# A change to a kernel

A Trainium2 kernel in raw Bass. Each change is traced through the code before it is run; then its result is given, and at the end why.

## The inputs

From the reference program:

~~~python
D_MODEL = 1024
BATCH = 1
SEQ = 1024
DEPTH = 1
CHUNK = 64
Q_BLOCK = 128
HEAD_DIM = 64
N_HEADS_A = 8
N_HEADS_B = 8
IDX_HEADS = 8
IDX_DIM = 64
TOPK_MAX = 256
ROPE_DIM = HEAD_DIM // 4
ROPE_THETA = 500000.0
N_GROUPS = 4
EXPERTS_PER_GROUP = 8
N_EXPERTS = N_GROUPS * EXPERTS_PER_GROUP
TOPK_IN_GROUP = 2
D_EXPERT = 512
EXPERT_BLOCK = 128
RMS_EPS = 1e-6
NEG_INF = -1e30
ATTN_SCALE = HEAD_DIM ** -0.5
IDX_SCALE = IDX_DIM ** -0.5
W_IN_SPLITS = (N_HEADS_A * HEAD_DIM, HEAD_DIM, HEAD_DIM, IDX_HEADS * IDX_DIM, IDX_DIM, IDX_HEADS,
               N_HEADS_B * HEAD_DIM, N_HEADS_B * HEAD_DIM, N_HEADS_B * HEAD_DIM, N_HEADS_B,
               D_MODEL, D_MODEL)
W_IN_COLS = sum(W_IN_SPLITS)
kernel_name = 'hybrid_dsa_fox_hiermoe_adaln_block'
_drawn_inputs = setup_inputs
def setup_inputs(seed: int = 0) -> dict:
    key = jax.random.key(seed)
    ks = jax.random.split(key, 24)
    L, D = DEPTH, D_MODEL
    def nrm(k, shape, scale):
        return jax.random.normal(k, shape, jnp.float32) * scale
    x = nrm(ks[0], (BATCH, SEQ, D), 1.0)
    c = nrm(ks[1], (BATCH, D), 1.0)
    start = jax.random.randint(ks[2], (BATCH, 1), 0, 64, dtype=jnp.int32) * CHUNK
    positions = (start + jnp.arange(SEQ, dtype=jnp.int32)[None, :]).astype(jnp.int32)
    return {
        'x': x,
        'c': c,
        'positions': positions,
        'w_mod': nrm(ks[3], (L, D, 6 * D), D ** -0.5),
        'b_mod': nrm(ks[4], (L, 6 * D), 0.02),
        'g_mix': 1.0 + nrm(ks[5], (L, D), 0.02),
        'w_in': nrm(ks[6], (L, D, W_IN_COLS), D ** -0.5),
        'b_forget': 2.0 + nrm(ks[7], (L, N_HEADS_B), 0.5),
        'w_out_a': nrm(ks[8], (L, N_HEADS_A * HEAD_DIM, D), (N_HEADS_A * HEAD_DIM) ** -0.5),
        'w_out_b': nrm(ks[9], (L, N_HEADS_B * HEAD_DIM, D), (N_HEADS_B * HEAD_DIM) ** -0.5),
        'w_out': nrm(ks[10], (L, D, D), D ** -0.5),
        'g_ffn': 1.0 + nrm(ks[11], (L, D), 0.02),
        'w_group': nrm(ks[12], (L, D, N_GROUPS), D ** -0.5),
        'b_group': nrm(ks[13], (L, N_GROUPS), 0.01),
        'w_router': nrm(ks[14], (L, D, N_EXPERTS), D ** -0.5),
        'b_router': nrm(ks[15], (L, N_EXPERTS), 0.01),
        'w_e_gate': nrm(ks[16], (L, N_EXPERTS, D, D_EXPERT), D ** -0.5),
        'w_e_up': nrm(ks[17], (L, N_EXPERTS, D, D_EXPERT), D ** -0.5),
        'w_e_down': nrm(ks[18], (L, N_EXPERTS, D_EXPERT, D), D_EXPERT ** -0.5),
        'g_final': 1.0 + nrm(ks[19], (D,), 0.02),
    }
def setup_inputs(seed=0):
    import zlib
    import numpy as np
    out = dict(_drawn_inputs(seed))
    spreads = {}
    factors = {'b_group': 6.754, 'b_router': 4.293, 'g_final': 2.839}
    for name, (base, spread) in spreads.items():
        noise = np.random.default_rng([zlib.crc32(name.encode()), seed]).standard_normal(out[name].shape)
        drawn = base * np.exp(spread * noise) if base else spread * noise
        out[name] = __import__('jax').numpy.asarray(drawn.astype(out[name].dtype))
    for name, factor in factors.items():
        out[name] = (out[name] * factor).astype(out[name].dtype)
    return out
~~~

## The kernel

This version passes the check below. Parts that the changes do not touch are left out, as marked.

~~~python
from contextlib import ExitStack
import numpy as np
import concourse.bass as bass
from concourse import mybir
F32 = mybir.dt.float32
F32R = mybir.dt.float32r
BF16 = mybir.dt.bfloat16
F16 = mybir.dt.float16
I32 = mybir.dt.int32
ALU = mybir.AluOpType
ACT = mybir.ActivationFunctionType
AX = mybir.AxisListType
ds = bass.ds
P = 128
D = 1024
S = 1024
KT = D // P
TT = S // P
HD = 64
NH = 8
# ... lines 21 to 38 left out
BLOCKS = (S * NSEL // TB + NE + AHEAD - 1) // AHEAD * AHEAD
RUN = S // TB
MORE = 5
ROWS = BLOCKS + AHEAD
# ... lines 43 to 45 left out
U = 1024
C_QA, C_KA, C_VA, C_QI, C_KI, C_WI = 0, 512, 576, 640, 1152, 1216
C_QB, C_KB, C_VB, C_F, C_GA, C_GB = 1224, 1736, 2248, 2760, 2768, 3792
P_KI, P_WI, P_F, P_KA, P_VA, P_N = 0, 64, 72, 80, 144, 208
W_KA, W_QI, W_KI, W_F, W_N = 0, 128, 640, 712, 720
# ... lines 51 to 58 left out
LEAD = 3
# ... lines 60 to 66 stand in the diff
O_ORDER = [(1, 0), (1, 1), (1, 2), (1, 3), (0, 0), (0, 1), (0, 2), (0, 3)]
# ... lines 68 to 77 left out
SLOTS = KT + 8
SLOT_COLS = [(C_GA + m * P, C_GB + m * P) for m in range(KT)]
SLOT_COLS += [(C_QA + 2 * k * P, C_QA + (2 * k + 1) * P) for k in range(2)]
SLOT_COLS += [(C_QB + p * P, C_KB + p * P) for p in range(PAIRS)]
# ... lines 82 to 90 stand in the diff
GROUP_AT = [0]
# ... lines 92 to 95 left out
class Tally:
    def __init__(self, sem):
        self.sem, self.n, self.i, self.per, self.n0 = sem, 0, None, 0, 0
    def up(self, ins, by=1):
# ... lines 100 to 102 left out
    def now(self):
        return self.n if self.i is None else self.i * self.per + self.n
# ... lines 105 to 110 left out
def build(nc, x, c, positions, w_mod, b_mod, g_mix, w_in, b_forget, w_out_a, w_out_b, w_out, g_ffn,
          w_group, b_group, w_router, b_router, w_e_gate, w_e_up, w_e_down, g_final, out):
    w_in_v = w_in[0].rearrange("(t p) n -> p t n", p=P)
    w_mod_v = w_mod[0].rearrange("(t p) n -> p t n", p=P)
    x_v = x[0].rearrange("(t p) d -> t p d", p=P)
# ... lines 116 to 122 left out
    with ExitStack() as ctx:
        def sb(name, shape, dt=F32):
            return ctx.enter_context(nc.sbuf_tensor(name, shape, dt))
        def sem(name):
            return ctx.enter_context(nc.semaphore(name))
        ident = sb("ident", [P, P])
        upper = sb("upper", [P, P])
        ones = sb("ones", [P, P])
# ... lines 131 to 144 left out
        def at(u, n, shape=None):
            a = arena[:, int(u * U):int(u * U) + n]
            if shape is not None:
                names = " ".join(f"a{k}" for k in range(len(shape)))
                a = a.rearrange(f"p ({names}) -> p {names}", **{f"a{k}": s for k, s in enumerate(shape)})
            return a
# ... lines 151 to 159 left out
        ps = ctx.enter_context(nc.psum_tensor("ps", [P, 8, 512], F32))
# ... lines 161 to 168 left out
        sil = sm(KT)
        bg = sm(24)
        bmod, gmix = bg[:, 0:16], bg[:, 16:24]
        a1 = sm(KT)
        sh1 = sm(KT)
        ssq = sm(TT)
        rstd = sm(TT)
        wi = sm(TT * NH, [TT, NH])
# ... lines 177 to 180 left out
        h_lo4, h_hi4 = ([fr(u + 4 * half, 4 * U, [4, KT, P]) for half in range(2)] for u in (0, 16))
        h_lo, h_hi = ([h4[t // 4][:, t % 4] for t in range(TT)] for h4 in (h_lo4, h_hi4))
# ... lines 183 to 194 stand in the diff
        qiT = at(24, 4 * U, [4, S])
        kT = at(28, 2 * U, [2, S])
        va = at(50.5, 512, [TT, HD])
        relu = [at(30, U), at(31, U), at(35, U)]
        qtm = [at(32, 512, [NH, HD]), at(32.5, 512, [NH, HD])]
        ktm = [at(33, 256, [2, P]), at(33.5, 256, [2, P])]
# ... lines 201 to 210 left out
        pos = sm(TT)
# ... lines 212 to 234 left out
        bias = [[at(u, U) for u in s] for s in ((34, 35), (0, 1))]
# ... lines 236 to 286 left out
        ib, iq, part, trash = dsp(ROWS), dsp(P), dsp(1), dsp(1)
# ... lines 288 to 395 left out
        qa_rope = sem("qa_rope")
# ... lines 397 to 403 stand in the diff
        pool_chain = sem("pool_chain")
        dve_chain = sem("dve_chain")
        silu_e = sem("silu_e")
        sil_ok = sem("sil_ok")
        p_in = sem("p_in")
        mrow_ps = sem("mrow_ps")
        mrow_ok = sem("mrow_ok")
# ... lines 411 to 414 left out
        acc_ok = sem("acc_ok")
        modp_ok = sem("modp_ok")
        mod1_ok = sem("mod1_ok")
        xt_ps = sem("xt_ps")
        xt_act = sem("xt_act")
        xt_dve = sem("xt_dve")
        ang_ok = sem("ang_ok")
        sin_ok = sem("sin_ok")
        ip_ps = sem("ip_ps")
        q_copied = sem("q_copied")
# ... lines 425 to 427 left out
        it_copied = sem("it_copied")
# ... lines 429 to 432 left out
        cum_sb = sem("cum_sb")
# ... lines 434 to 437 left out
        N_IU = NSB * NH
        block = ctx.enter_context(nc.Block())
# ... lines 440 to 473 stand in the diff
            def bias_rows(p):
                for z in range(2):
                    sp.dma_start(bias[p % 2][z], cum_d[2 * p + z:2 * p + z + 1, :].to_broadcast([P, S])).then_inc(row_in[p % 2], 16)
            def gate_store(m, j):
                sp.dma_start(gate_d[j * KT + m], stage[j]).then_inc(gate_out[j], 16)
            for j in range(2):
# ... lines 480 to 486 stand in the diff
                sp.wait_ge(gate_ps, 4 + 2 * s)
# ... lines 488 to 504 stand in the diff
                slot_load(s + 2)
            for p, s in enumerate(QK_SLOTS):
                sp.wait_ge(raw_ps, 2 * p + 2)
                if s + 2 < SLOTS:
# ... lines 509 to 515 left out
            for j in range(4):
                sp.dma_start(acc[2 + j], mod_d[j:j + 1, :].to_broadcast([P, D])).then_inc(mod_out, 16)
            sp.dma_start(gffn, g_ffn[0:1, :].to_broadcast([P, D])).then_inc(mod_out, 16)
# ... lines 519 to 523 left out
            def gates_back(u):
                m, half = u % KT, u // KT
                for g in range(2):
                    sp.dma_start(gates[u % 4][:, g, :], gate_d[g * KT + m][:, half * 512:half * 512 + 512]).then_inc(gate_in[u % 4], 16)
            def weights_out(n):
                for k in range(2):
                    kts = slice(4 * k, 4 * k + 4)
# ... lines 531 to 604 left out
            def link(ins):
                pool.wait_ge(pool_chain, chain.up(ins))
# ... lines 607 to 704 left out
        def _(act):
            act.wait_ge(mrow_ps, 1)
            act.activation(sil, ps[:, 7, 16:16 + KT], ACT.Exp, scale=-1.0).then_inc(silu_e, 1)
            def square(t):
                act.wait_ge(x_in[t], 16)
# ... lines 710 to 735 stand in the diff
            act.wait_ge(consts, 3)
            def project_out(t):
                act.wait_ge(ip_ps, t + 1)
                if t >= 2:
# ... lines 740 to 746 stand in the diff
                act.activation(q_rows[:, 0:512 - W_QI], first[:, W_QI:512], ACT.Copy).then_inc(q_copied, 1)
# ... lines 748 to 756 stand in the diff
            def high_slot(s, j):
# ... lines 758 to 765 stand in the diff
                    n = 2 * k + z
                    e = min(a + 512, WB[B0 + n // NH])
                    act.wait_ge(rel_ps, 2 * c + z + 1)
                    if n == 2:
                        act.wait_ge(k_spread, TT)
                        act.wait_ge(rope_ok, TT)
# ... lines 772 to 785 stand in the diff
            def gate(m, j):
                k = 2 * (m - 1) + j
                act.wait_ge(gate_ps, 4 + k + 1)
# ... lines 789 to 795 stand in the diff
                if q == 0:
                    act.wait_ge(mod_out, 16)
                act.activation(atm[q].rearrange("p h d -> p (h d)"), ps[:, QA_BANKS[q % 8], 0:256], ACT.Copy).then_inc(qa_tm, 1)
            def qa_turned(r):
                act.wait_ge(qat_ps, r + 1)
                t = 2 * r % TT
                act.activation(qaT[r // 4][:, :, t * P:(t + 2) * P], ps[:, 4 + r % 2, :].rearrange("p (j m) -> p j m", j=2), ACT.Copy).then_inc(qat_ok, 1)
            def raw_out(p, j):
                k = 2 * p + j
                act.wait_ge(raw_ps, k + 1)
                act.activation(raw[p][j], ps[:, 2 * (k % 2):2 * (k % 2) + 2, :].rearrange("p a n -> p (a n)"), ACT.Copy,
                               scale=float(HD ** -0.5) if j == 1 else 1.0).then_inc(raw_ok, 1)
            def v_out(v):
                act.wait_ge(v_ps, v + 1)
                k, a = v // 4, v % 4
                act.activation(vall[:, 2 * k:2 * k + 2, 2 * a:2 * a + 2, :].rearrange("q p t n -> q t p n"),
                               ps[:, 4 + a, :].rearrange("q (t p n) -> q t p n", t=2, p=2), ACT.Copy).then_inc(v_ok, 1)
            def exps(n):
                b = UNITS[n][2]
                for z in range(2):
                    buf, u = lg[n % 4][z][:, 0:WB[b]], 2 * (n % TT) + z
                    act.wait_ge(lg_done, 2 * n + z + 1)
                    act.activation(buf, buf, ACT.Exp, bias=nmax[:, u:u + 1], scale=-1.0, accum_out=rs[:, u:u + 1]).then_inc(p_done, 1)
# ... lines 819 to 963 left out
            for t in range(TT):
                act.wait_ge(x_in[t], 48)
# ... lines 966 to 971 left out
        def _(pe):
# ... lines 973 to 1033 stand in the diff
                blk, pair = B0 + 2 * k // NH, k % PAIRS
# ... lines 1035 to 1057 stand in the diff
                return pe.matmul(out, w_l, a_h, start=False, stop=last)
            def by_tokens(s, j, kt, bank, half):
                cols = slice(kt * P, (kt + 1) * P)
                return three_products(ps[:, bank, :].rearrange("p (t n) -> p t n", t=4), slot_hi(s, j)[:, cols], slot_lo(s, j)[:, cols],
                                      h_hi4[half][:, :, kt, :], h_lo4[half][:, :, kt, :], kt == 0, kt == KT - 1)
# ... lines 1063 to 1068 left out
            def piece(g, kt):
                j, half = g // 2, g % 2
                if kt == 0:
                    pe.wait_ge(slot_rest, j + 1)
                    pe.wait_ge(h_rest, 4 * half + 4)
                    if g == 0:
                        pe.wait_ge(it_copied, 2 * TT)
# ... lines 1076 to 1080 left out
            for c in range(2, len(CHUNKS)):
                index_scores(c)
                if c in PIECE_AFTER:
                    r = PIECE_AFTER.index(c)
                    for kt in range(r % 2 * 4, r % 2 * 4 + 4):
# ... lines 1086 to 1096 stand in the diff
            def gate(m, j):
# ... lines 1098 to 1101 left out
                for kt in range(KT):
                    for half in range(2):
                        x = by_tokens(m, j, kt, 2 * (k % 3) + half, half)
                x.then_inc(gate_ps, 1)
# ... lines 1106 to 1123 stand in the diff
                    pe.wait_ge(qa_tm, q - 7)
# ... lines 1125 to 1340 left out
            def expert(e, c, i, before):
                first = 0 if before is None else pe.value_load(run_at[0:1, ds(e, 1)], min_val=1, max_val=BLOCKS)
# ... lines 1343 to 1368 left out
        def _(dve):
            chain = Tally(dve_chain)
# ... lines 1371 to 1378 stand in the diff
                for t in range(KT):
                    m = dve.scalar_tensor_tensor(a, w[:, t, :], sil[:, t:t + 1], a, ALU.mult, ALU.add)
# ... lines 1381 to 1399 stand in the diff
            def mean(t):
                dve.wait_ge(ssq_ok, t + 1)
                dve.tensor_scalar(ssq[:, t:t + 1], ssq[:, t:t + 1], 1.0 / D, EPS, ALU.mult, ALU.add).then_inc(ms_ok, 1)
            dve.wait_ge(mrow_ps, 1)
            dve.wait_ge(silu_e, 1)
# ... lines 1405 to 1439 stand in the diff
            magic = float(1.5 * 2 ** 23)
# ... lines 1441 to 1446 left out
            link(dve.scalar_tensor_tensor(angr, angk, -p2, angr, ALU.mult, ALU.add))
# ... lines 1448 to 1453 stand in the diff
                dve.tensor_tensor(h_lo[t], hT[t], h_hi[t].bitcast(F32), ALU.subtract).then_inc(h_rest, 1)
# ... lines 1455 to 1458 left out
            link(dve.tensor_tensor(cos2[:, :, 1, :], cos2[:, :, 0, :], cos2[:, :, 0, :], ALU.mult))
# ... lines 1460 to 1466 stand in the diff
                tq, tk = rt[t % 2], rk[t % 2]
# ... lines 1468 to 1471 left out
                chain.up(dve.tensor_tensor(tq[:, 0], q, cs.to_broadcast([P, NH, ROPE]), ALU.mult))
# ... lines 1473 to 1484 left out
                m.then_inc(rope_ok, 1)
# ... lines 1486 to 1495 stand in the diff
                chain.up(dve.memset(fx[:, 0, :], 0.0))
# ... lines 1497 to 1502 left out
            def running_out():
                dve.wait_ge(cum_ps, 1)
                dve.tensor_copy(cum.rearrange("p a b -> p (a b)"), ps[:, 6, 0:TT * NH]).then_inc(cum_sb, 1)
            def running_turned_out():
                dve.wait_ge(cum_ps, 2)
                cps = ps[0:NH, 6:8, :].rearrange("p a b -> p (a b)")
                dve.tensor_scalar(cumT[0:NH, :], cps, -1.0, None, ALU.mult).then_inc(cum_sb, 1)
            for n in range(N_IU):
# ... lines 1511 to 1516 left out
                else:
                    dve.wait_ge(score_ok, n)
# ... lines 1519 to 1524 stand in the diff
# ... lines 1525 to 1528 left out
            dve.wait_ge(dve_chain, chain.now())
            scb = [sc[:, MOFF[b]:MOFF[b] + WB[b]] for b in range(B0, TT)]
            def count_block(op, thr, b):
                if b >= 2:
                    dve.wait_ge(dve_chain, chain.now() - 1)
                chain.up(dve.tensor_scalar(junk[b % 2][:, 0:WB[B0 + b]], scb[b], thr(b), None, op, ALU.add,
                                           accum_out=cnt[:, b:b + 1]))
            def count(op, thr):
                for b in range(NSB):
                    count_block(op, thr, b)
                dve.wait_ge(dve_chain, chain.now())
# ... lines 1540 to 1562 left out
            root = float(HD ** -0.5)
# ... lines 1564 to 1596 left out
            def signs_back():
# ... lines 1598 to 1600 left out
                dve.wait_ge(dve_chain, chain.now())
# ... lines 1602 to 1622 left out
# ... lines 1623 to 1629 stand in the diff
                while k < len(steps) and (at_cost + steps[k][0] / 2) * sum(room.values()) <= at_room * sum(c for c, _ in steps):
# ... lines 1631 to 1634 left out
# ... lines 1635 to 1646 stand in the diff
                for step in parts[s][:early]:
                    step()
# ... lines 1649 to 1654 stand in the diff
# ... lines 1655 to 1903 left out
~~~

## The check

Each version is built for the chip and then run in the instruction-level simulator with its race detector on. The run must end, and the outputs must be finite and agree with the reference within bounds. A version can fail by a data race, a semaphore race, a deadlock, NaN or inf, wrong values, a read of memory that it has not written, or a refusal by the build. The simulator fills memory that was never written with NaN and refuses most reads of bytes that still belong to an earlier tile.

## Change 1, to the kernel above

~~~diff
--- before.py
+++ after.py
@@ -60,7 +60,9 @@
 SCORE_PAIRS = (TT - TOPK // P) * NH // 2
 CHUNKS = [(k, a) for k in range(SCORE_PAIRS) for a in range(0, (TOPK // P + 2 * k // NH + 1) * P, 512)]
 LAST_CHUNK = {k: c for c, (k, a) in enumerate(CHUNKS)}
-CHUNK_BANKS = ((0, 2), (1, 3), (4, 5))
+CHUNK_BANKS = ((4, 5), (0, 1), (2, 3))
+PARTS = 4
+EARLY_TILES = 3
 PIECE_AFTER = (4, 8, 14, 20, 25, 30, 34, 37)
 BITS = 31
 N_G = NT * KT
@@ -82,9 +84,12 @@
 SLOT_COLS += [(C_VB + 2 * k * P, C_VB + (2 * k + 1) * P) for k in range(2)]
 N_GATES = 4 + 2 * (KT - 1)
 QA_BANKS = (6, 7, 4, 5, 0, 1, 2, 3)
-MOD_ROWS = {(1, 0): (0, 1), (1, 1): (2, 3), (2, 0): (4, 5), (6, 0): (6, 7)}
-CUM_AT, CUM_TURNED_AT = 2, 4
+MOD_ROWS = {(1, 0): (0, 1), (1, 1): (2, 3), (3, 0): (4,), (4, 0): (5,), (6, 0): (6,), (6, 1): (7,)}
+MOD_AT = {2: 8, 3: 9, 4: 10, 5: 11}
+CUM_AT, CUM_TURNED_AT = 1, 4
 PT = 8
+XT_TURNED = TT // 2 + 1 + TT
+XT_DONE = XT_TURNED + 2 + 3 * (PARTS - 1)
 def key_groups(n):
     b = UNITS[n][2]
     return [range(k, min(k + 2, b + 1)) for k in range(0, b + 1, 2)]
@@ -183,12 +188,13 @@
         hT4 = [q[:].rearrange("p (t k n) -> p t k n", t=4, k=KT) for q in plain_quads]
         hT = [hT4[t // 4][:, t % 4] for t in range(TT)]
         xs = at(37, 8 * U, [TT, D])
-        mod1 = [at(u, 4 * U, [KT // 2, 1024]) for u in (16, 21, 25, 30)]
+        mod1 = [at(u, 4 * U, [KT, 512]) for u in (16, 21, 25, 30)]
         wcat = at(8, KT * W_N, [KT, W_N])
         rows_c, rows_bg, rows_f = at(14, P), at(14.125, P), at(14.375, P)
         rows_p = at(14.25, P).bitcast(I32)
         sq_out = [at(45 + z, U) for z in range(2)]
-        mrow = [at(47 + z / 2, 512) for z in range(2)]
+        mrow = at(47, 512)
+        part_sums = [at(49 + i / 2, 512) for i in range(PARTS)]
         acc = [at(49, U), at(50, U)] + [at(45 + j, U) for j in range(4)]
         mod2 = [at(37, 4 * U, [KT, 512]), at(41, 4 * U, [KT, 512])]
         mod2_last = at(24, 4 * U, [KT, 512])
@@ -397,7 +403,7 @@
         c_in = sem("c_in")
         x_in = [sem(f"x_in{t}") for t in range(TT)]
         mod_in = [sem(f"mod_in{k}") for k in range(4)]
-        wi_in = [sem(f"wi_in{k}") for k in range(2)]
+        wf_in = sem("wf_in")
         stand = sem("stand")
         consts = sem("consts")
         freq_ok = sem("freq_ok")
@@ -440,34 +446,41 @@
         @block.sync
         def _(sp):
             sp.dma_start(rows_c[0:KT, :], c.rearrange("o (t p) -> (o t) p", p=P)).then_inc(c_in, 16)
-            for t in range(TT):
+            for t in range(TT // 2):
                 sp.dma_start(xs[:, t, :], x_v[t]).then_inc(x_in[t], 16)
             sp.dma_start(rows_bg[0:16, :], b_mod[0, 0:2 * D].rearrange("(t p) -> t p", p=P)).then_inc(p_in, 16)
             sp.dma_start(rows_bg[16:24, :], g_mix[0].rearrange("(t p) -> t p", p=P)).then_inc(p_in, 16)
             sp.dma_start(rows_p[0:TT, :], positions[0].rearrange("(t p) -> t p", p=P)).then_inc(p_in, 16)
             sp.dma_start(bfb, b_forget[0:1, :].to_broadcast([P, NH])).then_inc(p_in, 16)
-            for k in range(4):
-                sp.dma_start(mod1[k], w_mod_v[:, k % 2 * 4:k % 2 * 4 + 4, k // 2 * D:(k // 2 + 1) * D]).then_inc(mod_in[k], 16)
-            for k in range(2):
-                kts = slice(4 * k, 4 * k + 4)
-                sp.dma_start(wcat[:, kts, 0:W_F], w_in_v[:, kts, C_KA:C_KA + W_F]).then_inc(wi_in[k], 16)
-            sp.dma_start(wcat[:, :, W_F:W_N], w_in_v[:, :, C_F:C_F + NH], allow_slow_non_contiguous=True).then_inc(wi_in[1], 16)
+            def mod_part(i):
+                for j in range(2):
+                    sp.dma_start(mod1[i][:, :, j * 256:(j + 1) * 256], w_mod_v[:, :, j * D + i * 256:j * D + (i + 1) * 256]).then_inc(mod_in[i], 16)
+            def wcat_part(i):
+                kts = slice(2 * i, 2 * i + 2)
+                sp.dma_start(wcat[:, kts, 0:W_F], w_in_v[:, kts, C_KA:C_KA + W_F]).then_inc(mod_in[i], 16)
+            wcat_part(0)
+            mod_part(0)
+            for t in range(TT // 2, TT):
+                sp.dma_start(xs[:, t, :], x_v[t]).then_inc(x_in[t], 16)
+            sp.dma_start(wcat[:, :, W_F:W_N], w_in_v[:, :, C_F:C_F + NH], allow_slow_non_contiguous=True).then_inc(wf_in, 16)
+            for i in range(1, PARTS):
+                wcat_part(i)
+                mod_part(i)
             def slot_load(s):
                 for j, col in enumerate(SLOT_COLS[s]):
                     sp.dma_start(slot_raw(s, j).rearrange("p (t n) -> p t n", t=KT), w_in_v[:, :, col:col + P]).then_inc(slot_in[(s - 1) % 2 if s else 2], 16)
             sp.wait_ge(xt_ps, 16)
-            sp.wait_ge(modp_ok, 1)
-            for n in range(4, 10):
+            for n in range(4, 8):
                 if n == 6:
                     slot_load(0)
-                if n == 6:
+                if n == 4:
                     sp.wait_ge(consts, 4)
                     sp.dma_start(at(45, 4 * U)[0:1, :], b_mod[0:1, 2 * D:6 * D]).then_inc(c_in, 16)
                 if n >= 6:
-                    sp.wait_ge(acc_ok, n - 3)
+                    sp.wait_ge(acc_ok, n - 2)
                 sp.dma_start(mod2[n % 2], w_mod_v[:, :, n * 512:(n + 1) * 512]).then_inc(mod_in[n % 2], 16)
             for s in range(1, 3):
-                sp.wait_ge(acc_ok, 6 + s)
+                sp.wait_ge(acc_ok, 5 + s)
                 slot_load(s)
             def last_mod(n):
                 sp.dma_start(mod2_last, w_mod_v[:, :, n * 512:(n + 1) * 512]).then_inc(mod_in[n % 2], 16)
@@ -480,7 +493,7 @@
                 sp.wait_ge(gate_ok, 2 * j + 2)
                 gate_store(0, j)
             sp.wait_ge(score_ok, N_IU)
-            last_mod(10)
+            last_mod(8)
             for s in GATE_SLOTS:
                 sp.wait_ge(gate_ok, 4 + 2 * s - 1)
                 gate_store(s, 0)
@@ -488,17 +501,17 @@
                 slot_load(s + 2)
                 sp.wait_ge(gate_ok, 4 + 2 * s)
                 gate_store(s, 1)
-                if s == 3:
-                    sp.wait_ge(acc_ok, 9)
-                    last_mod(11)
-                if s == 5:
+                if s + 1 in MOD_AT and s >= 2:
+                    sp.wait_ge(acc_ok, MOD_AT[s])
+                    last_mod(MOD_AT[s + 1])
+                if s == 6:
                     sp.wait_ge(cum_sb, 2)
                     sp.dma_start(cum_d, cumT[0:NH, :]).then_inc(cum_out, 16)
-                if s == 6:
+                if s == 7:
                     sp.wait_ge(cum_out, 16)
                     bias_rows(0)
                 if s == 7:
-                    sp.wait_ge(mrow_ok, 10)
+                    sp.wait_ge(mrow_ok, 9)
                     sp.dma_start(mod_d.rearrange("(o j) d -> o (j d)", o=1), at(45, 4 * U)[0:1, :]).then_inc(mod_out, 16)
             for k, s in enumerate(QA_SLOTS):
                 sp.wait_ge(qa_ps, TT * k + TT)
@@ -710,26 +723,43 @@
                 if t >= 2:
                     act.wait_ge(ssq_ok, t - 1)
                 act.activation(sq_out[t % 2], xs[:, t, :], ACT.Square, accum_out=ssq[:, t:t + 1]).then_inc(ssq_ok, 1)
-            def turned_x(t):
-                act.wait_ge(xt_ps, 2 * t + 1)
-                act.activation(hT[t][:, 0:4, :], ps[:, 2 * t % 6, :].rearrange("p (j m) -> p j m", j=4), ACT.Copy).then_inc(xt_act, 1)
-            square(0)
-            for t in range(TT):
-                if t + 1 < TT:
-                    square(t + 1)
+            def turned_x(t, h):
+                act.wait_ge(xt_ps, 2 * t + h + 1)
+                bank = (2 * t + h) % 6 if t < TT // 2 else 6 + h
+                act.activation(hT[t][:, 4 * h:4 * h + 4, :], ps[:, bank, :].rearrange("p (j m) -> p j m", j=4), ACT.Copy).then_inc(xt_act, 1)
+            def root(t):
                 act.wait_ge(ms_ok, t + 1)
                 act.activation(rstd[:, t:t + 1], ssq[:, t:t + 1], ACT.Sqrt).then_inc(sqrt_ok, 1)
+            def modulated(kt, half):
+                act.wait_ge(mod1_ok, 2 * (kt // 2) + 2)
+                act.activation(hT4[half][:, :, kt, :], hT4[half][:, :, kt, :], ACT.Identity, bias=sh1[:, kt:kt + 1], scale=a1[:, kt:kt + 1]).then_inc(xt_act, 1)
+            square(0)
+            for t in range(TT // 2):
+                if t + 1 < TT // 2:
+                    square(t + 1)
+                root(t)
                 if t >= 1:
-                    turned_x(t - 1)
-            turned_x(TT - 1)
-            for i, bank in enumerate((6, 4)):
-                act.wait_ge(mrow_ps, i + 3)
-                act.activation(mrow[i][0:1, :], ps[0:1, bank, :], ACT.Copy).then_inc(mrow_ok, 1)
-            act.wait_ge(mod1_ok, 2)
-            act.wait_ge(xt_dve, TT)
-            for kt in (0, 3, 6):
-                for half in range(2):
-                    act.activation(hT4[half][:, :, kt, :], hT4[half][:, :, kt, :], ACT.Identity, bias=sh1[:, kt:kt + 1], scale=a1[:, kt:kt + 1]).then_inc(xt_act, 1)
+                    turned_x(t - 1, 0)
+            turned_x(TT // 2 - 1, 0)
+            for t in range(TT // 2, TT):
+                square(t)
+                root(t)
+                if t == TT - 2:
+                    act.wait_ge(mrow_ps, 3)
+                    act.activation(mrow[0:1, :], ps[0:1, 6, :], ACT.Copy).then_inc(mrow_ok, 1)
+            act.wait_ge(xt_act, TT // 2)
+            act.wait_ge(xt_dve, TT // 2)
+            modulated(0, 0)
+            for t in range(TT // 2, TT):
+                for h in range(2):
+                    turned_x(t, h)
+            act.wait_ge(xt_act, XT_TURNED)
+            modulated(0, 1)
+            modulated(1, 1)
+            for i in range(1, PARTS):
+                modulated(2 * i, 0)
+                modulated(2 * i, 1)
+                modulated(2 * i + 1, 1)
             act.wait_ge(ang_ok, 1)
             act.activation(sin2[:, :, 0, :], angr, ACT.Sin).then_inc(sin_ok, 1)
             act.activation(cos2[:, :, 0, :], angr, ACT.Sin, scale=0.5).then_inc(sin_ok, 1)
@@ -740,7 +770,7 @@
                     act.wait_ge(it_ps, t - 1)
                     act.wait_ge(rope_ok, t - 1)
                     act.wait_ge(k_spread, t - 1)
-                first, second = ps[:, 2 + t % 2, :], ps[:, t % 2, 0:W_N - 512]
+                first, second = ps[:, 2 * (t % 3), :], ps[:, 2 * (t % 3) + 1, 0:W_N - 512]
                 q_rows = qtm[t % 2].rearrange("p h d -> p (h d)")
                 act.activation(kraw[t % 2][:, P_KI:P_KA], second[:, W_KI - 512:W_N - 512], ACT.Copy).then_inc(q_copied, 1)
                 act.activation(kraw[t % 2][:, P_KA:P_N], first[:, W_KA:W_QI], ACT.Copy).then_inc(q_copied, 1)
@@ -748,9 +778,9 @@
                 act.activation(q_rows[:, 512 - W_QI:512], second[:, 0:W_KI - 512], ACT.Copy).then_inc(q_copied, 1)
             def turned_out(t):
                 act.wait_ge(it_ps, t + 1)
-                act.activation(qiT[:, :, t * P:(t + 1) * P], ps[:, 4 + t % 2, :].rearrange("p (j m) -> p j m", j=4),
+                act.activation(qiT[:, :, t * P:(t + 1) * P], ps[:, 6, :].rearrange("p (j m) -> p j m", j=4),
                                ACT.Copy).then_inc(it_copied, 1)
-                act.activation(kT[:, :, t * P:(t + 1) * P], ps[:, 6 + t % 2, 0:2 * P].rearrange("p (j m) -> p j m", j=2),
+                act.activation(kT[:, :, t * P:(t + 1) * P], ps[:, 7, 0:2 * P].rearrange("p (j m) -> p j m", j=2),
                                ACT.Copy).then_inc(it_copied, 1)
             def high_h(t):
                 act.activation(h_hi[t], hT[t], ACT.Copy).then_inc(h_rounded, 1)
@@ -758,8 +788,8 @@
                 if j == 0:
                     act.wait_ge(slot_in[(s - 1) % 2 if s else 2], 32 * ((s - 1) // 2 + 1) if s else 32)
                 act.activation(slot_hi(s, j), slot_raw(s, j), ACT.Copy).then_inc(slot_rounded, 1)
-            act.wait_ge(xt_act, TT + 6)
-            act.wait_ge(xt_dve, TT + 10)
+            act.wait_ge(xt_act, XT_DONE)
+            act.wait_ge(xt_dve, TT // 2 + PARTS)
             def positive(c):
                 k, a = CHUNKS[c]
                 for z in range(2):
@@ -772,14 +802,26 @@
                     if n >= 3:
                         act.wait_ge(score_ok, n - 2)
                     act.activation(relu[n % 3][:, a:e], ps[:, CHUNK_BANKS[c % 3][z], 0:e - a], ACT.Relu, scale=float(HD ** -0.5)).then_inc(relu_ok, 1)
-            for t in range(TT + 1):
-                if t < TT:
-                    high_h(t)
-                    project_out(t)
-                if t == TT:
-                    positive(0)
-                if t >= 1:
-                    turned_out(t - 1)
+            def tile_out(t):
+                high_h(t)
+                project_out(t)
+            tile_out(0)
+            tile_out(1)
+            turned_out(0)
+            tile_out(2)
+            turned_out(1)
+            tile_out(3)
+            turned_out(2)
+            tile_out(4)
+            turned_out(3)
+            turned_out(4)
+            tile_out(5)
+            tile_out(6)
+            turned_out(5)
+            tile_out(7)
+            turned_out(6)
+            positive(0)
+            turned_out(7)
             def gate_half(g):
                 act.wait_ge(gate_ps, g + 1)
                 act.activation(stage[g // 2][:, g % 2 * 512:g % 2 * 512 + 512], ps[:, 6 + g % 2, :], ACT.Sigmoid).then_inc(gate_ok, 1)
@@ -789,7 +831,7 @@
                 act.wait_ge(gate_out[j], 16 * m)
                 act.activation(stage[j], ps[:, 2 * (k % 3):2 * (k % 3) + 2, :].rearrange("p a n -> p (a n)"), ACT.Sigmoid).then_inc(gate_ok, 1)
             def mod_row(n):
-                act.wait_ge(mrow_ps, n + 5)
+                act.wait_ge(mrow_ps, n + 4)
                 act.activation(acc[2 + n // 2][0:1, n % 2 * 512:n % 2 * 512 + 512], ps[0:1, 6 + n % 2, :], ACT.Copy).then_inc(mrow_ok, 1)
             def qa_copy(q):
                 act.wait_ge(qa_ps, q + 1)
@@ -973,61 +1015,95 @@
             pe.wait_ge(consts, 3)
             pe.wait_ge(c_in, 16)
             pe.transpose(ps[:, 7, 16:16 + KT], rows_c[0:KT, :], ident[0:KT, 0:KT]).then_inc(mrow_ps, 1)
-            for t in range(TT):
+            def turn_x(t):
                 pe.wait_ge(xn_ok, t + 1)
                 for h in range(2):
-                    if t >= 3:
-                        pe.wait_ge((xt_act, xt_dve)[h], t - 2)
+                    if t == 3:
+                        pe.wait_ge((xt_act, xt_dve)[h], 1)
+                    if t == 4:
+                        pe.wait_ge((mrow_ok, mod1_ok)[h], 1 + h)
+                    if t > 4:
+                        pe.wait_ge(xt_act, 2 * t - 4 + h)
                     for j in range(4):
                         kt = 4 * h + j
-                        m = pe.transpose(ps[:, (2 * t + h) % 6, j * P:(j + 1) * P], xs[:, t, kt * P:(kt + 1) * P], ident[:])
+                        m = pe.transpose(ps[:, (2 * t + h) % 6 if t < TT // 2 else 6 + h, j * P:(j + 1) * P], xs[:, t, kt * P:(kt + 1) * P], ident[:])
                     m.then_inc(xt_ps, 1)
+            for t in range(TT // 2):
+                turn_x(t)
             pe.wait_ge(sil_ok, 2)
             pe.transpose(ps[:, 7, 32:56], rows_bg[0:24, :], ident[0:24, 0:24])
             pe.transpose(ps[:, 7, 56:56 + TT], rows_f[0:TT, :], ident[0:TT, 0:TT]).then_inc(mrow_ps, 1)
-            for i, bank in enumerate((6, 4)):
-                if i == 1:
-                    pe.wait_ge(xt_act, TT)
+            pe.wait_ge(mod_in[0], 48)
+            for kt in range(KT):
+                m = pe.matmul(ps[0:1, 6, :], sil[:, kt:kt + 1], mod1[0][:, kt, :], start=kt == 0, stop=kt == KT - 1)
+            m.then_inc(mrow_ps, 1)
+            def column_sums(i):
+                if i == 0:
+                    pe.wait_ge(mrow_ok, 1)
+                    pe.wait_ge(sil_ok, 3)
+                else:
+                    pe.wait_ge(acc_ok, i)
+                if i == 1 or i == 2:
+                    pe.wait_ge(xt_act, XT_TURNED)
+                if i == 3:
+                    pe.wait_ge(mod1_ok, 4)
+                for k in range(4):
+                    cols = slice(k * P, (k + 1) * P)
+                    if i == 0:
+                        m = pe.matmul(ps[:, 7, k:k + 1], mrow[0:1, cols], ones[0:1, 0:1], start=True, stop=True)
+                    else:
+                        m = pe.matmul(ps[:, 7 - i % 2, k:k + 1], part_sums[i][:, cols], ones[:, 0:1], start=True, stop=True)
+                m.then_inc(modp_ok, 1)
+            def first_columns(t, kt):
+                return pe.matmul(ps[:, 2 * (t % 3), :], hT[t][:, kt, :], wcat[:, kt, 0:512], start=kt == 0, stop=kt == KT - 1)
+            def second_columns(t, kt):
+                return pe.matmul(ps[:, 2 * (t % 3) + 1, 0:W_N - 512], hT[t][:, kt, :], wcat[:, kt, 512:W_N], start=kt == 0, stop=kt == KT - 1)
+            column_sums(0)
+            for kt in range(KT):
+                i = kt // 2
+                if kt % 2 == 0:
+                    pe.wait_ge(mod_in[i], 48)
+                    if i == 0:
+                        pe.wait_ge(wf_in, 16)
+                    pe.wait_ge(xt_act, TT // 2 + 1 if i == 0 else XT_TURNED + 3 * i)
+                else:
+                    pe.wait_ge(xt_dve, TT // 2 + 1 + i)
+                for t in range(EARLY_TILES):
+                    first_columns(t, kt)
+                    m = second_columns(t, kt)
+                    if kt == KT - 1:
+                        m.then_inc(ip_ps, 1)
+                if kt < 2:
+                    turn_x(4 + 2 * kt)
+                    turn_x(5 + 2 * kt)
+                if kt == 1:
+                    column_sums(1)
+                if kt in (2, 4):
+                    column_sums(kt // 2 + 1)
+            def project_first(t):
+                if t == EARLY_TILES:
+                    pe.wait_ge(xt_act, XT_DONE)
+                pe.wait_ge(q_copied, 4 * (t - 2))
                 for kt in range(KT):
-                    if kt % 4 == 0:
-                        pe.wait_ge(mod_in[2 * i + kt // 4], 16)
-                    m = pe.matmul(ps[0:1, bank, :], sil[:, kt:kt + 1], mod1[2 * i + kt // 4][:, kt % 4, 0:512], start=kt == 0, stop=kt == KT - 1)
-                m.then_inc(mrow_ps, 1)
-                for h in range(2):
-                    pe.wait_ge((acc_ok, mrow_ok)[h], i + 1)
-                    for k in range(8 * i + 4 * (1 - h), 8 * i + 4 * (1 - h) + 4):
-                        if h == 0:
-                            m = pe.matmul(ps[:, 7, k:k + 1], acc[i][:, (k % KT) * P:(k % KT + 1) * P], ones[:, 0:1], start=True, stop=True)
-                        else:
-                            m = pe.matmul(ps[:, 7, k:k + 1], mrow[i][0:1, k % 4 * P:(k % 4 + 1) * P], ones[0:1, 0:1], start=True, stop=True)
-            m.then_inc(modp_ok, 1)
+                    first_columns(t, kt)
+            def project_second(t):
+                for kt in range(KT):
+                    m = second_columns(t, kt)
+                m.then_inc(ip_ps, 1)
             def project(t):
-                if t >= 2:
-                    pe.wait_ge(q_copied, 4 * (t - 1))
-                for kt in range(KT):
-                    if t == 0 and kt % 3 == 0:
-                        pe.wait_ge(xt_act, TT + 2 * (kt // 3) + 2)
-                    elif t == 0:
-                        pe.wait_ge(xt_dve, TT + 2 * (kt - kt // 3))
-                    if t == 0 and kt % 4 == 0:
-                        pe.wait_ge(wi_in[kt // 4], 16 + 16 * (kt // 4))
-                    pe.matmul(ps[:, 2 + t % 2, :], hT[t][:, kt, :], wcat[:, kt, 0:512],
-                              start=kt == 0, stop=kt == KT - 1)
-                for kt in range(KT):
-                    m = pe.matmul(ps[:, t % 2, 0:W_N - 512], hT[t][:, kt, :], wcat[:, kt, 512:W_N],
-                                  start=kt == 0, stop=kt == KT - 1)
-                m.then_inc(ip_ps, 1)
+                project_first(t)
+                project_second(t)
             def turn(t):
                 pe.wait_ge(rope_ok, t + 1)
                 pe.wait_ge(q_copied, 4 * (t + 1))
                 pe.wait_ge(k_spread, t + 1)
-                if t >= 2:
-                    pe.wait_ge(it_copied, 2 * (t - 1))
+                if t >= 1:
+                    pe.wait_ge(it_copied, 2 * t)
                 q = qtm[t % 2].rearrange("p h d -> p (h d)")
                 for j in range(4):
-                    pe.transpose(ps[:, 4 + t % 2, j * P:(j + 1) * P], q[:, j * P:(j + 1) * P], ident[:])
+                    pe.transpose(ps[:, 6, j * P:(j + 1) * P], q[:, j * P:(j + 1) * P], ident[:])
                 for j in range(2):
-                    m = pe.transpose(ps[:, 6 + t % 2, j * P:(j + 1) * P], ktm[t % 2][:, j, :], ident[:])
+                    m = pe.transpose(ps[:, 7, j * P:(j + 1) * P], ktm[t % 2][:, j, :], ident[:])
                 m.then_inc(it_ps, 1)
             def index_scores(c):
                 k, a = CHUNKS[c]
@@ -1035,23 +1111,33 @@
                 e = min(a + 512, WB[blk])
                 if c < 2:
                     pe.wait_ge(it_copied, 2 * (blk + 1))
-                    pe.wait_ge(q_copied, 4 * (TT - 1 + c))
+                    pe.wait_ge(q_copied, 4 * (TT - 2 + c))
                 elif c == 2:
                     pe.wait_ge(it_copied, 2 * TT)
+                    pe.wait_ge(q_copied, 4 * TT)
                 else:
                     pe.wait_ge(relu_ok, 2 * (c - 2))
                 for z in range(2):
                     half = slice(z * HD, (z + 1) * HD)
                     pe.matmul(ps[:, CHUNK_BANKS[c % 3][z], 0:e - a], qiT[half, pair, blk * P:(blk + 1) * P],
                               kT[half, 0, a:e], start=True, stop=True).then_inc(rel_ps, 1)
-            for t in range(TT + 1):
-                if t < TT:
-                    project(t)
-                if t == TT:
-                    index_scores(0)
-                    index_scores(1)
-                if t >= 1:
-                    turn(t - 1)
+            project(3)
+            turn(0)
+            project_first(4)
+            turn(1)
+            project_second(4)
+            turn(2)
+            project_first(5)
+            turn(3)
+            project_second(5)
+            turn(4)
+            project(6)
+            turn(5)
+            project(7)
+            turn(6)
+            index_scores(0)
+            index_scores(1)
+            turn(7)
             def three_products(out, w_h, w_l, a_h, a_l, first, last):
                 pe.matmul(out, w_h, a_h, start=first, stop=False)
                 pe.matmul(out, w_h, a_l, start=False, stop=False)
@@ -1086,11 +1172,12 @@
                         piece(r // 2, kt)
             def running_gates():
                 pe.wait_ge(f_pre, 1)
-                pe.wait_ge(mrow_ok, 8)
+                pe.wait_ge(mrow_ok, 5)
                 pe.matmul(ps[:, 6, 0:TT * NH], upper[:], fl.rearrange("p a b -> p (a b)"), start=True, stop=False)
                 pe.matmul(ps[:, 6, 0:TT * NH], ones[:], fx.rearrange("p a b -> p (a b)"), start=False, stop=True).then_inc(cum_ps, 1)
             def running_gates_turned():
                 pe.wait_ge(cum_sb, 1)
+                pe.wait_ge(mrow_ok, 7)
                 for t in range(TT):
                     m = pe.transpose(ps[0:NH, 6 + t // 4, (t % 4) * P:(t % 4 + 1) * P], cum[:, t, :], ident[:])
                 m.then_inc(cum_ps, 1)
@@ -1106,18 +1193,18 @@
             def mod_row(n):
                 if n == 0:
                     pe.wait_ge(gate_ok, 4)
-                if n == 6:
-                    pe.wait_ge(cum_sb, 2)
-                pe.wait_ge(acc_ok, n + 3)
+                if n in (4, 6):
+                    pe.wait_ge(cum_sb, n // 2 - 1)
+                pe.wait_ge(acc_ok, n + 4)
                 if n >= 2:
-                    pe.wait_ge(mrow_ok, n + 1)
+                    pe.wait_ge(mrow_ok, n)
                 pe.matmul(ps[0:1, 6 + n % 2, :], ones[:, 0:1], acc[2 + n // 2][:, n % 2 * 512:n % 2 * 512 + 512], start=True, stop=True).then_inc(mrow_ps, 1)
             def qa_tile(q):
                 s, t = KT + q // TT, q % TT
                 if t == 0:
                     pe.wait_ge(slot_rest, 2 * s + 2)
                 if q == 0:
-                    pe.wait_ge(mrow_ok, 10)
+                    pe.wait_ge(mrow_ok, 9)
                 if q in (2, 4, 6):
                     pe.wait_ge(gate_ok, N_GATES - 3 + q // 2)
                 if q >= 8:
@@ -1371,8 +1458,8 @@
             def link(ins):
                 dve.wait_ge(dve_chain, chain.up(ins))
             def mod_sums(n):
-                w = mod2[n % 2] if n < 10 else mod2_last
-                dve.wait_ge(mod_in[n % 2], 16 * ((n - 4) // 2 + 2))
+                w = mod2[n % 2] if n < 8 else mod2_last
+                dve.wait_ge(mod_in[n % 2], 16 * ((n - 4) // 2 + 4))
                 a = acc[n // 2][:, (n % 2) * 512:(n % 2 + 1) * 512]
                 if n == 4:
                     dve.wait_ge(c_in, 32)
@@ -1381,19 +1468,30 @@
                     if t < KT - 1:
                         link(m)
                 m.then_inc(acc_ok, 1)
-            def first_sums(h):
-                a = acc[h][:, 512:1024]
-                for t in range(KT):
-                    w = mod1[2 * h + t // 4][:, t % 4, 512:1024]
-                    if t % 4 == 0:
-                        dve.wait_ge(mod_in[2 * h + t // 4], 16)
+            def first_sums(i, part):
+                a = part_sums[i]
+                for t in part:
+                    w = mod1[i][:, t, :]
                     if t == 0:
+                        dve.wait_ge(mod_in[i], 48)
                         link(dve.tensor_scalar(a, w, sil[:, 0:1], None, ALU.mult))
                         continue
                     m = dve.scalar_tensor_tensor(a, w, sil[:, t:t + 1], a, ALU.mult, ALU.add)
                     if t < KT - 1:
                         link(m)
-                m.then_inc(acc_ok, 1)
+                    else:
+                        m.then_inc(acc_ok, 1)
+            def modulation(i):
+                sums, cols, more = ps[:, 7 - i % 2, 0:4], slice(2 * i, 2 * i + 2), slice(KT + 2 * i, KT + 2 * i + 2)
+                dve.wait_ge(modp_ok, i + 1)
+                dve.tensor_tensor(sh1[:, cols], sums[:, 0:2], bmod[:, cols], ALU.add).then_inc(mod1_ok, 1)
+                link(dve.tensor_tensor(a1[:, cols], sums[:, 2:4], bmod[:, more], ALU.add))
+                dve.scalar_tensor_tensor(a1[:, cols], a1[:, cols], 1.0, gmix[:, cols], ALU.add, ALU.mult).then_inc(mod1_ok, 1)
+                dve.wait_ge(mod1_ok, 2 * i + 2)
+                dve.wait_ge(xt_act, TT // 2)
+                dve.wait_ge(xt_dve, TT // 2)
+                kt = 2 * i + 1
+                dve.tensor_scalar(hT4[0][:, :, kt, :], hT4[0][:, :, kt, :], a1[:, kt:kt + 1], sh1[:, kt:kt + 1], ALU.mult, ALU.add).then_inc(xt_dve, 1)
             def turned_x(t):
                 dve.wait_ge(xt_ps, 2 * t + 2)
                 dve.tensor_copy(hT[t][:, 4:8, :], ps[:, (2 * t + 1) % 6, :].rearrange("p (j m) -> p j m", j=4)).then_inc(xt_dve, 1)
@@ -1405,35 +1503,38 @@
             link(dve.tensor_scalar(sil, sil, 1.0, None, ALU.add))
             link(dve.reciprocal(sil, sil))
             dve.tensor_tensor(sil, sil, ps[:, 7, 16:16 + KT], ALU.mult).then_inc(sil_ok, 1)
-            mean(0)
-            for t in range(TT):
-                if t + 1 < TT:
-                    mean(t + 1)
+            def normed(t):
                 dve.wait_ge(sqrt_ok, t + 1)
                 link(dve.reciprocal(rstd[:, t:t + 1], rstd[:, t:t + 1]))
                 dve.tensor_scalar(xs[:, t, :], xs[:, t, :], rstd[:, t:t + 1], None, ALU.mult).then_inc(xn_ok, 1)
+            mean(0)
+            for t in range(TT // 2):
+                if t + 1 < TT // 2:
+                    mean(t + 1)
+                normed(t)
                 if t >= 1:
                     turned_x(t - 1)
             dve.wait_ge(p_in, 64)
             dve.tensor_copy(rows_f[0:TT, :], rows_p[0:TT, :]).then_inc(sil_ok, 1)
-            turned_x(TT - 1)
-            dve.wait_ge(sil_ok, 1)
+            turned_x(TT // 2 - 1)
             dve.wait_ge(mrow_ps, 2)
             chain.up(dve.tensor_copy(bg, ps[:, 7, 32:56]))
-            link(dve.tensor_copy(pos, ps[:, 7, 56:56 + TT]))
-            first_sums(0)
-            first_sums(1)
-            dve.wait_ge(modp_ok, 1)
-            dve.tensor_tensor(sh1, ps[:, 7, 0:KT], bmod[:, 0:KT], ALU.add).then_inc(mod1_ok, 1)
-            link(dve.tensor_tensor(a1, ps[:, 7, KT:2 * KT], bmod[:, KT:2 * KT], ALU.add))
-            dve.scalar_tensor_tensor(a1, a1, 1.0, gmix, ALU.add, ALU.mult).then_inc(mod1_ok, 1)
-            dve.wait_ge(mod1_ok, 2)
-            dve.wait_ge(xt_act, TT)
-            for kt in range(KT):
-                if kt % 3:
-                    for half in range(2):
-                        dve.tensor_scalar(hT4[half][:, :, kt, :], hT4[half][:, :, kt, :], a1[:, kt:kt + 1], sh1[:, kt:kt + 1], ALU.mult, ALU.add).then_inc(xt_dve, 1)
+            dve.wait_ge(dve_chain, chain.now())
+            dve.tensor_copy(pos, ps[:, 7, 56:56 + TT]).then_inc(sil_ok, 1)
+            dve.wait_ge(sil_ok, 3)
+            for t in range(TT // 2, TT):
+                mean(t)
+                normed(t)
+            modulation(0)
+            first_sums(1, range(KT))
+            first_sums(2, range(2))
+            modulation(1)
+            first_sums(2, range(2, KT))
+            first_sums(3, range(2))
+            modulation(2)
+            first_sums(3, range(2, KT))
             dve.wait_ge(freq_ok, HALF)
+            dve.wait_ge(sil_ok, 3)
             for t in range(TT):
                 chain.up(dve.tensor_scalar(ang[:, t, :], invf, pos[:, t:t + 1], None, ALU.mult))
             dve.wait_ge(dve_chain, chain.now())
@@ -1448,6 +1549,7 @@
             link(dve.scalar_tensor_tensor(angr, angk, -p3, angr, ALU.mult, ALU.add))
             pi = float(np.nextafter(np.float32(np.pi), np.float32(0)))
             dve.tensor_scalar(angr, angr, pi, -pi, ALU.min, ALU.max).then_inc(ang_ok, 1)
+            modulation(3)
             def low_h(t):
                 dve.wait_ge(h_rounded, t + 1)
                 dve.wait_ge(ip_ps, t + 1)
@@ -1460,7 +1562,7 @@
             chain.up(dve.tensor_scalar(cos2[:, :, 0, :], cos2[:, :, 1, :], -2.0, 1.0, ALU.mult, ALU.add))
             link(dve.tensor_scalar(sin2[:, :, 1, :], sin2[:, :, 0, :], -1.0, None, ALU.mult))
             link(dve.tensor_copy(cos2[:, :, 1, :], cos2[:, :, 0, :]))
-            for t in range(TT):
+            def rope(t):
                 dve.wait_ge(q_copied, 4 * (t + 1))
                 if t >= 2:
                     dve.wait_ge(it_ps, t - 1)
@@ -1486,10 +1588,24 @@
                 if t == TT - 1:
                     dve.wait_ge(k_spread, TT)
                     dve.scalar_tensor_tensor(fe, fall, -1.0, fall, ALU.mult, ALU.max).then_inc(f_ready, 1)
-                if t < TT - 1:
-                    low_h(t)
-                if t < TT - 2:
-                    mod_sums(4 + t)
+            mod_sums(4)
+            rope(0)
+            rope(1)
+            low_h(0)
+            low_h(1)
+            rope(2)
+            low_h(2)
+            mod_sums(5)
+            rope(3)
+            rope(4)
+            low_h(3)
+            low_h(4)
+            mod_sums(6)
+            rope(5)
+            low_h(5)
+            rope(6)
+            low_h(6)
+            rope(7)
             def log_gates():
                 dve.wait_ge(f_exp, 2)
                 link(dve.scalar_tensor_tensor(fl, fall, 0.0, fe, ALU.min, ALU.subtract))
@@ -1519,6 +1635,8 @@
                     dve.scalar_tensor_tensor(s_blk, relu[n % 3][:, 0:w], wi[:, blk, h:h + 1], s_blk, ALU.mult, ALU.add).then_inc(score_ok, 1)
                 if n == 1:
                     low_h(TT - 1)
+                if n == 9:
+                    mod_sums(7)
                 if n in (3, 5):
                     low_slot(0, (n - 3) // 2)
                 if n in (36, 38):
@@ -1623,7 +1741,7 @@
             steps = [(6.0, count_first), (8.0, signs_out)]
             steps += [(c, f) for _ in range(BITS) for c, f in zip([0.35] + [0.3 + (B0 + b) / 7 for b in range(NSB)] + [0.4], search)]
             steps += [(5.0, signs_back), (6.0, count_above)] + [(1.0 + (B0 + b) * 0.8, lambda b=b: choose(b)) for b in range(NSB)]
-            room = {s: 19.0 - {2: 6, 4: 1, 5: 7, KT: 0, KT + 1: 8, KT + 2: 4, KT + 3: 4, SLOTS - 2: 5, SLOTS - 1: 9}.get(s, 0) for s in range(1, SLOTS)}
+            room = {s: 19.0 - {2: 7, 3: 6, 4: 6, 5: 7, KT: 0, KT + 1: 8, KT + 2: 4, KT + 3: 4, SLOTS - 2: 5, SLOTS - 1: 9}.get(s, 0) for s in range(1, SLOTS)}
             parts, k, at_cost, at_room = {s: [] for s in room}, 0, 0, 0
             for s in range(1, SLOTS):
                 at_room += room[s]
@@ -1635,12 +1753,8 @@
             for s in range(1, SLOTS):
                 if s == 1:
                     log_gates()
-                if s == 4:
-                    running_out()
-                if s == 5:
-                    running_turned_out()
-                if s in (2, 5):
-                    mod_sums(10 + s // 5)
+                if s in MOD_AT:
+                    mod_sums(MOD_AT[s])
                 if s == KT + 4:
                     dve.wait_ge(cum_out, 16)
                 early = len(parts[s]) // 2
@@ -1649,6 +1763,10 @@
                 if s + 1 < SLOTS:
                     for j in range(2):
                         low_slot(s + 1, j)
+                if s == 2:
+                    running_out()
+                if s == 5:
+                    running_turned_out()
                 if s == KT + 1:
                     for q in range(TT):
                         rope_a(q)
~~~

### Trace

1. Hunks in order.
 - Constants: `CHUNK_BANKS` rotated; `PARTS=4`, `EARLY_TILES=3`, `MOD_ROWS`, `MOD_AT`, `CUM_AT`, `XT_TURNED`=4+1+8=13, `XT_DONE`=13+2+9=24.
 - Buffers: `mod1` is four [8,512] parts at 16, 21, 25, 30; one `mrow` at 47; `part_sums` at 49, 49.5, 50, 50.5.
 - Semaphores: `wi_in` becomes `wf_in`; `mod_in[i]` now also counts `wcat`.
 - SP: loads reordered, `sp.wait_ge(modp_ok, 1)` removed, counts on `acc_ok` and `mrow_ok` shifted, `last_mod` covers 8..11.
 - ACT: `turned_x(t, h)`, `root`, `modulated`; project banks `2*(t%3)`, turn banks 6 and 7, explicit tile order, shifted `mod_row` count.
 - PE: `turn_x`, `column_sums`, three tiles projected during modulation, new interleave, shifted gate waits.
 - DVE: split `first_sums`, `modulation(i)`, split norm loop, `rope(t)` order, moved `mod_sums` and running-gate copies.

2. `xt_act` count. ACT adds 4 for tiles 0..3, 1 for `modulated(0, 0)` (5), and 8 for tiles 4..7 (13). Then `modulated(0,1)` and `(1,1)` reach 15, and three parts of three reach 24. PE's wait for kt=2 is 16, which is `modulated(2,0)`; kt=4 is 19; kt=6 is 22. `xt_dve` gives 4 plus one per `modulation`, so the odd kt waits 5, 6, 7, 8 match. Both totals agree with the constants.

3. `turn_x` banks. t=3 reuses banks 0 and 1 and waits for count 1 on each reader. t=4 takes bank 6 after `mrow_ok` 1 and bank 7 after `mod1_ok` 2, which follows `modulation(0)`'s two reads. t=5 waits for 6 and 7, t=7 for 10 and 11; these are the copies of the preceding tile. No conflict.

4. `column_sums`. i=0 waits `sil_ok` 3, so the copies of bank 7 columns 32..63 are done. i=1 (bank 6) and i=2 (bank 7) wait `XT_TURNED`; i=3 (bank 6) waits `mod1_ok` 4, after `modulation(1)` read bank 6. `acc_ok` rises once per `first_sums` 1..3, matching `pe.wait_ge(acc_ok, i)`. Can this cycle? `modulation(1)` needs `column_sums(1)` at kt=1, which needs `first_sums(1)`, earlier on DVE. `modulation(2)` needs `column_sums(2)` at kt=2, which needs `modulated(2,0)` and so `modulation(1)`. `column_sums(3)` needs `first_sums(3)`, queued before `modulation(3)`. No cycle.

5. `part_sums[3]` at 50.5 shares bytes with `va`. Its PE read is at kt=4; projected values leave only after `ip_ps` 1 at kt=7. `h_hi` overwrites `mod1[0]` and `mod1[1]` only after `XT_DONE`, which requires `mod1_ok` 8. Both overlaps are ordered.

6. SP's early bias row goes to `at(45, 4*U)[0:1]`, over `sq_out` and `mrow`. `sp.wait_ge(xt_ps, 16)` follows `turn_x(7)` on PE, which follows the `mrow` matmuls of `column_sums(0)`; matmuls complete in program order. `sq_out` ends before `xn_ok` 8. The region is free of these readers. `consts` 4 is raised in lines left out.

7. The removed `modp_ok` wait also ordered semaphore reuse. In the old code `modp_ok` 1 came after every wait on all four `mod_in`. The new SP order is `wcat_part(1)` (+16) and two DMAs of `mod_part(1)` (+32) on `mod_in[1]`, total 48; then, after `xt_ps` 16, loads n=4 on `mod_in[0]` and n=5 on `mod_in[1]`. Has someone waited `mod_in[1]` to 48 before n=5 is issued?
 - `mod_in[0]`: PE waits for 48 before the `mrow` product and again at kt=0, both before `turn_x(7)`. That semaphore is covered.
 - `mod_in[1]`: PE waits for 48 at kt=2. `turn_x(6)` and `turn_x(7)` run at kt=1, since `turn_x(4 + 2 * kt)` is under `kt < 2`. `xt_ps` reaches 16 before that wait.
 - DVE waits for 48 in `first_sums(1, range(KT))`, after `modulation(0)`. `turn_x(7)` needs only `xn_ok` 8, `mod1_ok` 2 and `xt_act` 11. ACT reaches 11 needing no `mod1_ok` above 2. None follows `first_sums(1)`.
 - Between `xt_ps` 16 and n=5 the only SP wait is `consts` 4, a constants counter whose setter is not printed. The `acc_ok` waits begin at n=6.

8. Following it: n=5 can be in flight while some of the first 48 increments are missing. Sixteen increments from n=5 plus 32 from two older DMAs also make 48. Does one queue help? The Trainium skill's DMA page says completion is not FIFO per issuing engine, and that two DMAs in flight sharing one semaphore can satisfy the earlier wait through the later DMA's increments. Thus `dve.wait_ge(mod_in[i], 48)` at i=1 and PE's kt=2 wait can both pass without `mod1[1]` or its `wcat` rows having landed. `mod_in[2]` and `mod_in[3]` are not reused.

9. Later reuse. n=6 waits `acc_ok` 4, after `mod_sums(4)` waited 64 on `mod_in[0]`; n=7 waits 5, after `mod_sums(5)`. n=8 expects 96 = 48+3*16. `last_mod(9)` waits `acc_ok` 8, which is 3 plus sums 4..8. These are ordered.

10. Projection pipeline. Tile 3 reuses banks 0 and 1 after `q_copied` 4; tile 7 reuses 2 and 3 after 20. `turn(t)` uses banks 6 and 7 after `it_copied` 2t. `turn(3)` needs `tile_out(3)` and `turned_out(2)`, both reachable after `turn(2)`. `index_scores(0)` uses 4 and 5 after `q_copied` 24 (tile 5), chunk 1 uses 0 and 1 after 28, chunk 2 uses 2 and 3 after 32. `positive(0)` stands before `turned_out(7)`, and PE issues chunk 0 before `turn(7)`. No deadlock.

11. Modulation rows. `mrow_ps` for row n is n+4 and `mrow_ok` ends at 9. Row 4 waits `cum_sb` 1, row 6 waits 2; the turned sums wait `mrow_ok` 7, so rows 4 and 5 have left. The counts close.

12. Weighing: the arithmetic of the new counters closes, and printed lines show no cycle or bank overlap. The open place is `mod_in[1]`, where load n=5 is unordered with the two waits for 48. The missing order exists on every schedule; early data use is only its possible consequence. The forecast is therefore a semaphore race, met first during the first modulation parts.

Verdict before the run: it fails with a semaphore race (chance of passing: 14 in 100).

### Result

The version failed with a semaphore race.

~~~text
SemaphoreRace: SP (I-82) increments semaphore 214:mod_in1 from 48 to 64 and is not ordered after DVE (I-10011)'s wait for it >= 48, which can be met by SP (I-69) (incremented it to 16), SP (I-70) (incremented it to 32), SP (I-71) (incremented it to 48) and also by SP (I-70) (incremented it to 32), SP (I-71) (incremented it to 48) and this update: on hardware the wait may pass after either.
~~~

## Trying a fix

Steps 7 and 8 found this: I-82 is load n=5, taking `mod_in1` from 48 to 64; I-69 to I-71 are `wcat_part(1)` and `mod_part(1)`; I-10011 is the wait in `first_sums(1, range(KT))`. SP needs to see those 48 before n=5, which also covers PE's wait at kt=2.

~~~diff
--- before.py
+++ after.py
@@ -477,4 +477,6 @@
                     sp.wait_ge(consts, 4)
                     sp.dma_start(at(45, 4 * U)[0:1, :], b_mod[0:1, 2 * D:6 * D]).then_inc(c_in, 16)
+                if n == 5:
+                    sp.wait_ge(mod_in[1], 48)
                 if n >= 6:
                     sp.wait_ge(acc_ok, n - 2)
~~~

Only three DMAs precede n=5 on `mod_in[1]`, so the new wait passes after exactly their 48 increments. Load n=5 is then ordered after every increment that the DVE and PE waits count, and no engine's progress is needed, so no cycle arises. One risk remains: `slot_load(0)` also lost the order of `modp_ok`, and its buffer is not printed; an overlap with `mod1` or `part_sums` would now show as a data race. Chance of passing: 77 in 100.

The patched version passed the check.

The run confirms that `sp.wait_ge(mod_in[1], 48)` before load n=5 removes the race and adds no deadlock; the patched version was not run on a chip. The patch cures the fault. It gives up only issuing n=5, and the SP loads behind it, before the part 1 loads have landed. The `slot_load(0)` overlap that the forecast feared was a guess about unprinted buffers, and the check reported none.

## Why change 1 failed

Where two DMAs share a semaphore, the later one's increments can meet a wait meant for the earlier one, as the DMA page of the Trainium skill says. A further increment is safe when it is ordered after the wait, or after the increments that the wait counted. Before the change `sp.wait_ge(modp_ok, 1)` gave that order. Without it a chip could read stale `mod1[1]` or `wcat` bytes; this was not run on one.

The trace in hindsight. The forecast was right, by the right cause. Step 7 decided it, finding that `xt_ps` 16 comes before PE's wait for 48 on `mod_in[1]` and does not depend on DVE's; step 8 gave the sum 16 plus 32, which the message repeats. Step 1 is false in "`CHUNK_BANKS` rotated": the pairs (0, 2), (1, 3), (4, 5) became (4, 5), (0, 1), (2, 3), so two were regrouped. Step 7 says that `turn_x(7)` "needs only" three counts, but PE also waits for `xt_dve` 5 at kt=1 in front of it; `modulation(0)` raises that count before `first_sums(1)`, so the step's conclusion holds. The setter of `consts` 4 is left out, and steps 6 and 7 left it open; the message shows that it does not order load n=5 after DVE's wait for 48. The patched version leaves n=4 on `mod_in[0]` without a new wait, in line with step 7.

To carry over. When a change drops a wait before DMAs that reuse a semaphore, check for each reused semaphore that every engine's wait on the earlier value, or every increment which that wait counts, is ordered before the new DMA; here `mod_in[0]` was covered and `mod_in[1]` was not.
